# A change to a kernel

A Trainium2 kernel in raw Bass. Each change is traced through the code before it is run; then its result is given, and at the end why.

## The inputs

From the reference program:

~~~python
D_MODEL = 1024
BATCH = 1
SEQ = 256
DEPTH = 2
MEM_LEN = 256
HEAD_DIM = 64
SELF_WIDTH = 3 * D_MODEL // 4
N_MOBA_HEADS = SELF_WIDTH // HEAD_DIM
N_DIFF_HEADS = SELF_WIDTH // (2 * HEAD_DIM)
N_MEM_HEADS = 4
MEM_WIDTH = N_MEM_HEADS * HEAD_DIM
A_IN = 3 * SELF_WIDTH + MEM_WIDTH
B_IN = SELF_WIDTH + MEM_WIDTH
D_FF = 4 * D_MODEL
MOBA_BLOCK = 256
MOBA_TOPK = 3
Q_BLOCK = 128
MOBA_Q_CHUNK = 32
ROPE_THETA = 10000.0
EPS = 1e-6
NEG = -1e30
N_A_LAYERS = DEPTH // 2
N_B_LAYERS = DEPTH - N_A_LAYERS
DEPTH_2 = 1
CHUNK = 64
MIX_WIDTH = D_MODEL
A_WIDTH = MIX_WIDTH // 2
B_WIDTH = MIX_WIDTH - A_WIDTH
A_HEADS = A_WIDTH // HEAD_DIM
B_HEADS = B_WIDTH // HEAD_DIM
KV_LATENT = 128
IDX_HEADS = 4
IDX_DIM = 32
TOPK_MAX = 256
NUM_BUCKETS = 32
MAX_DISTANCE = 128
ROPE_BASE = 10000.0
RMS_EPS = 1e-6
GN_EPS = 1e-5
FFN_HIDDEN = ((-(-(8 * D_MODEL) // 3) + 255) // 256) * 256
IN_WIDTH = sum(IN_SIZES)
IN_OFFSETS = [int(o) for o in np.cumsum(IN_SIZES)[:-1]]
def setup_inputs(seed=0):
    out = dict(first_inputs(seed))
    for name, value in second_inputs(seed + 1).items():
        if name != "x":
            out[name + "_2"] = value
    return out
def setup_inputs(seed=0):
    import zlib
    import numpy as np
    out = dict(_drawn_inputs(seed))
    spreads = {}
    factors = {'a_lambda': 3.282,
     'a_mem_norm': 8.0,
     'kv_norm': 4.868,
     'b_norm_attn': 8.0,
     'b_mem_norm': 8.0,
     'q_norm_w_2': 8.0,
     'k_norm_w_2': 8.0,
     'kv_norm_w_2': 6.984,
     'rel_bias_2': 5.981,
     'ret_gn_w_2': 7.887,
     'ret_gn_b_2': 6.938,
     'norm2_w_2': 4.229}
    for name, (base, spread) in spreads.items():
        noise = np.random.default_rng([zlib.crc32(name.encode()), seed]).standard_normal(out[name].shape)
        drawn = base * np.exp(spread * noise) if base else spread * noise
        out[name] = __import__('jax').numpy.asarray(drawn.astype(out[name].dtype))
    for name, factor in factors.items():
        out[name] = (out[name] * factor).astype(out[name].dtype)
    return out
~~~

## The kernel

This version passes the check below. Parts that the changes do not touch are left out, as marked.

~~~python
from contextlib import ExitStack
import math
import numpy as np
import concourse.bass as bass
from concourse import mybir
F32 = mybir.dt.float32
F32R = mybir.dt.float32r
BF16 = mybir.dt.bfloat16
ACT = mybir.ActivationFunctionType
ALU = mybir.AluOpType
AX_X = mybir.AxisListType.X
P = 128
TOK = 256
NT = TOK // P
D = 1024
KT = D // P
DH = 64
COLS = 512
UK = 4
RING = 4
FRING = 3
AHEAD = 3
SELF = 768
# ... lines 24 to 36 left out
Q_QB, Q_KA, Q_IK, Q_C = 16, 20, 21, 22
# ... lines 38 to 42 left out
SMALL = 292
GAINS = ["a_mem_norm", "b_mem_norm", "a_norm_attn", "a_norm_mlp", "kv_norm", "b_norm_attn",
# ... lines 45 to 69 left out
def build(nc, A, out):
    UNITS = []
    def unit(w, rows, cols, nk=UK):
# ... lines 73 to 78 left out
        else:
            at, parts = 0, []
# ... lines 81 to 87 left out
    def chunk_units(w, cols):
        return [unit(w, h * UK * P, cols) for h in range(2)]
    STEPS = []
    count = Step()
    count.t, count.hi, count.chunk, count.s, count.o, count.item, count.resid = 0, 0, 0, 0, 0, 0, 0
    count.rstd, count.rope, count.exp, count.relu2, count.osq, count.ss = 0, 0, 0, 0, 0, 0
    count.decayed, count.w, count.dots = 0, 0, 0
    free = {}
    def add(kind):
        st = Step()
        st.kind = kind
        STEPS.append(st)
        return st
    ctx = ExitStack()
    with ctx:
# ... lines 103 to 106 left out
        raw = sb("raw", [P, RING, UK * COLS])
        whi = sb("whi", [P, RING, UK * COLS], F32R)
        wlo = sb("wlo", [P, RING, UK * COLS], F32R)
        x = sb("x", [P, NT, D])
        set_hi = [sb(f"set{i}_hi", [P, KT, TOK], F32R) for i in range(2)]
        set_lo = [sb(f"set{i}_lo", [P, KT, TOK], F32R) for i in range(2)]
        o_nat = sb("o_nat", [P, NT, D])
        zq = sb("zq", [P, 2, NT, COLS])
        rt = sb("rope_tmp", [P, 2, COLS])
        qk = sb("qk", [P, 24, TOK])
        v = sb("v", [P, NT, SELF])
        e = sb("e", [P, 2, COLS])
        wT = sb("wT", [P, 2, COLS])
        memkv = sb("memkv", [P, 2, COLS])
        rope1 = sb("rope1_sb", [P, NT, 4 * 32])
        rope2 = sb("rope2_sb", [P, NT, 4 * 32])
# ... lines 123 to 130 left out
        qkn = sb("qkn", [P, 2, DH])
        wukv = sb("wukv", [P, 2, DH])
        dec = sb("dec", [P, NT, 16])
        selmask = sb("selmask", [P, NT, TOK], BF16)
        stat = sb("stat", [P, STATS])
        newton = sb("newton", [P, 2, 16])
        minus_half = sb("minus_half", [P, 16])
        junk1 = sb("junk1", [P, P], BF16)
        rel8 = sb("rel8", [32, 8])
        mem_nat = o_nat
        hidden = zq[:, 0, :, :]
# ... lines 142 to 149 stand in the diff
        gn = zq[:, 0, :, :]
        junk = wT[:, :, :].rearrange("p a b -> p (a b)").bitcast(BF16).rearrange("p (t n) -> p t n", t=NT)
        lamrow = rt[:, 0, 0:256].rearrange("p (a b d) -> p a b d", a=2, b=2)
        lamprod = rt[:, 0, 256:384].rearrange("p (a d) -> p a d", a=2)
        onehot = e[0:32, 0, :]
        biasvec = e[0:8, 1, :]
        grow = [qk[0:len(group) * KT, 23 - i, 0:P] for i, group in enumerate((GAINS[:FIRST], GAINS[FIRST:]))]
        headq = qk[:, 0:16, :].rearrange("p (b c) n -> p b c n", c=2)
        ncol = [0]
        def col(n):
            ncol[0] += n
            assert ncol[0] <= STATS, ncol
            return stat[:, ncol[0] - n:ncol[0]]
        pb = lambda n: ctx.enter_context(nc.psum_tensor(n, [P, COLS], F32))
        Pb = [pb(f"proj{i}") for i in range(2)]
        Tb = [pb(f"turn{i}") for i in range(2)]
        Sb = [pb(f"score{i}") for i in range(2)]
# ... lines 167 to 177 left out
        chunk_evac = sem("chunk_evac")
# ... lines 179 to 194 left out
        sel_done = sem("sel_done")
        kava_done = sem("kava_done")
# ... lines 197 to 204 left out
        ob_done = sem("ob_done")
        sum_done = sem("sum_done")
# ... lines 207 to 228 left out
        def turn_operand(src, half, gains, ready, set_free, cols=None):
            st = add("turn_operand")
            st.src, st.half, st.gains, st.ready, st.set_free = src, half, gains, ready, set_free
            st.use, st.hi = [t_use(), t_use()], count.hi
            count.hi += 2
            return st.use
        split_next = [0]
        def split(u):
            while split_next[0] <= u:
                st = add("split")
                st.u = split_next[0]
                split_next[0] += 1
        def multiply(u, lhs, k0, use, bank, start, stop, hold=False, tiles=range(NT)):
            st = add("multiply")
            st.u, st.lhs, st.k0, st.use, st.bank, st.start = u, lhs, k0, use, bank, start
            st.stop, st.freed, st.tiles = stop, [free[bank, t] for t in range(NT)] if start else None, tiles
            if not hold:
                split(u + AHEAD)
        def multiply_around(action, *a):
            multiply(*a, hold=True, tiles=[0])
            done = action()
            multiply(*a, hold=True, tiles=[1])
            return done
        def half_around(action, us, h, lhs, use, bank="P"):
            done = multiply_around(action, us[h], lhs, UK * h, use, bank, h == 0, h == 1)
            split(us[h] + AHEAD)
            return done
        def evacuate(u, pieces, scale, slot_free=None, silu=False, bank="P"):
            st = add("evacuate")
            st.u, st.pieces, st.scale, st.chunk = u, pieces, scale, count.chunk
            st.slot_free, st.silu, st.bank = slot_free, silu, bank
            for t in range(NT):
                free[bank, t] = (chunk_evac, 2 * count.chunk + t + 1)
            count.chunk += 1
            return st
        def rope(slot, n, table):
            st = add("rope")
            st.slot, st.n, st.table, st.chunk, st.rope = slot, n, table, count.chunk, count.rope
            count.rope += 1
            return st
        def turn_heads(src, blocks, pieces, ready):
            st = add("turn_heads")
            st.src, st.blocks, st.pieces, st.ready = src, blocks, pieces, ready
            st.use = [t_use(), t_use()]
            return st.use
        LOW, HIGH, ALL = slice(0, DH), slice(DH, P), slice(0, P)
        tok = lambda t: slice(t * P, (t + 1) * P)
        def pairs(a, first, n):
            return [(ALL, slice(a, a + n), lambda t: qk[:, first:first + n, tok(t)])]
# ... lines 278 to 310 left out
        def mix(it):
            count.w += 1
            it.w = count.w
            st = add("mix")
            st.it = it
        def turn_weights(it):
            it.use = t_use()
            st = add("turn_weights")
            st.it = it
        def attend(it, vneed):
            it.o, it.o_free = o_use()
            it.vneed = vneed
            if it.kind == "diff":
                count.osq += 1
                it.osq = count.osq
            st = add("attend")
            st.it = it
            return it.o + 1
# ... lines 329 to 349 left out
        g_at = lambda name: GAINS.index(name) * KT
        zfree = [None, None]
# ... lines 352 to 360 left out
        def out_units(w, rows=(0, 512)):
            return [unit(w, r, [(c, COLS)]) for r in rows for c in (0, COLS)]
        def mul_chunk_half(us, h, lhs, uses, bank="P", mixed=()):
            multiply(us[h], lhs, UK * h, uses[h], bank, h == 0, h == 1, hold=True)
            for it in mixed:
                mix(it)
            split(us[h] + AHEAD)
# ... lines 368 to 384 left out
        def rope_ready(r):
            return lambda t: (rope_done, 2 * r + t + 1)
        ev = evacuate(memA[1], mem_pieces(0), rs_mem)
# ... lines 388 to 396 left out
        zfree[0] = mkA + 1
# ... lines 398 to 403 left out
        ev = evacuate(vm[1], [((0, 256), lambda t: v[:, t, 512:768]), ((256, 512), lambda t: zq[:, 0, t, 0:256])],
                      rs_x, slot_free=zfree[0])
# ... lines 406 to 410 left out
        zfree[1] = h_use[0] + 1
        multiply(v0[0], 0, 0, x1[0], "P", True, False, hold=True, tiles=[0])
        d = [diff_item(0, 0), diff_item(0, 1)]
        qm_use = turn_heads(zq[:, 0], [0, 1], heads(0, 6, 2), chunk_ready(ev.chunk))[-1]
        zfree[0] = qm_use + 1
        multiply(v0[0], 0, 0, x1[0], "P", True, False, hold=True, tiles=[1])
# ... lines 417 to 420 left out
        mul_chunk_half(v0, 1, 0, x1, mixed=(d[2], d[3]))
        ev = evacuate(v0[1], [((0, 512), lambda t: v[:, t, 0:512])], rs_x)
# ... lines 423 to 427 left out
        mul_chunk_half(qk1, 1, 0, x1, mixed=m[0:2])
# ... lines 429 to 433 left out
        mul_chunk_half(qk2, 0, 0, x1, mixed=m[2:4])
# ... lines 435 to 439 left out
        zfree[1] = h_use[1] + 1
# ... lines 441 to 444 left out
            multiply(memB[h], 1, UK * h, mB[h], "P", h == 0, h == 1, hold=True, tiles=[t])
# ... lines 446 to 448 left out
        zfree[0] = h_use[2] + 1
# ... lines 450 to 465 left out
        ev = evacuate(memB[1], mem_pieces(1), rs_mem, slot_free=zfree[1])
        memB_chunk = ev.chunk
        def finish_attention(w, items, o_half, last_qset_unit, oset, gain, vneed, around):
            ua, ub, uc, ud = out_units(w)
            o1 = turn_operand(o_nat, 0, [(None, oset, 0)], (o_evac, o_half), 2 * last_qset_unit + 2)[-1]
# ... lines 471 to 483 left out
            o2 = multiply_around(lambda: turn_operand(o_nat, 1, [(None, oset, UK)], (o_evac, o_all), 0)[-1],
                                 ub, oset, 0, o1, "S", True, False)
            return out_tail(ub, (uc, oset, UK, o2), (ud, oset, UK, o2), 1 - oset, gain), done
        def out_tail(u, third, fourth, xset, gain):
            multiply(*third, "P", False, True, hold=True)
            r = residual(0, "P", third[0], None)
            split(u + AHEAD)
            a = multiply_around(lambda: turn_operand(x, 0, [(gain, xset, 0)], (resid_done, r.r + 2), 0)[-1],
                                *fourth, "S", False, True)
            r = residual(1, "S", fourth[0], None)
            split(third[0] + AHEAD)
            return a, r
        def memory_keys():
            return turn_heads(zq[:, 1], [0, 1], mem_keys, chunk_ready(memB_chunk))[-1]
        (uses_a, r), mkB = finish_attention(A["a_w_out"][0], d[8:12], o8, qk2[1], 0, g_at("a_norm_mlp"), vneed,
                                            memory_keys)
        zfree[1] = mkB + 1
# ... lines 501 to 542 left out
        a0, r1, last = mlp_end(base, g_at("b_norm_attn"), sc)
# ... lines 544 to 552 left out
        xb = [a0, a1]
# ... lines 554 to 563 left out
        zfree[1] = qm_use + 1
        m = [mem_item(0, 0, qm_use, mkB), mem_item(0, 1, qm_use, mkB)]
        mul_chunk_half(k0, 1, 0, xk, mixed=(m[0], m[1]))
# ... lines 567 to 571 left out
        zfree[0] = q_use + 1
        memV = (chunk_evac, 2 * memB_chunk + 2)
        mul_chunk_half(kv1, 0, 0, xk, mixed=(m[2], m[3]))
        attend(m[0], memV); attend(m[1], memV); turn_weights(m[2]); turn_weights(m[3])
        k_use = turn_heads(zq[:, 1], [0, 1, 2, 3], pairs(0, 16, 4), rope_ready(r2_.rope))[-1]
        zfree[1] = k_use + 1
        attend(m[2], memV); attend(m[3], memV)
# ... lines 579 to 581 left out
        mul_chunk_half(kv1, 1, 0, xk, mixed=(c[0], c[1]))
        ev = evacuate(kv1[1], [((0, 256), lambda t: zq[:, 0, t, 0:256]), ((256, 512), lambda t: v[:, t, 0:256])],
                      rs_b, slot_free=zfree[0])
        v_first = (chunk_evac, 2 * ev.chunk + 2)
        r3_ = rope(0, 256, rope1)
        turn_weights(c[0]); turn_weights(c[1])
        c += [causal_item(1, 0), causal_item(1, 1)]
        mul_chunk_half(v1, 0, 0, xk, mixed=(c[2], c[3]))
        k2_use = turn_heads(zq[:, 0], [0, 1], pairs(0, 20, 2), rope_ready(r3_.rope))[-1]
        zfree[0] = k2_use + 1
        attend(c[0], v_first); attend(c[1], v_first); turn_weights(c[2]); turn_weights(c[3])
        c += [causal_item(2, 0), causal_item(2, 1)]
        mul_chunk_half(v1, 1, 0, xk, mixed=(c[4], c[5]))
        ev = evacuate(v1[1], [((0, 512), lambda t: v[:, t, 256:768])], rs_b)
        v_all = (chunk_evac, 2 * ev.chunk + 2)
        attend(c[2], v_first); attend(c[3], v_first); turn_weights(c[4]); turn_weights(c[5])
        c += [causal_item(3, 0), causal_item(3, 1)]
        attend(c[4], v_all); attend(c[5], v_all)
        mix(c[6]); mix(c[7]); turn_weights(c[6]); turn_weights(c[7])
        c += [causal_item(4, 0), causal_item(4, 1)]
        attend(c[6], v_all); o8 = attend(c[7], v_all)
        mix(c[8]); mix(c[9]); turn_weights(c[8]); turn_weights(c[9])
        c += [causal_item(5, 0), causal_item(5, 1)]
        mix(c[10]); mix(c[11])
        (uses_a, r), _ = finish_attention(A["b_w_out"][0], c[8:12], o8, q0[1], 1, g_at("b_norm_mlp"), v_all,
                                          lambda: None)
        st = add("late_loads")
        st.o, st.e = count.o, ITEMS[-1].exp + 1
        sc, base = mlp(A["b_w_up"][0], A["b_w_down"][0], 0, uses_a, r, g_at("b_norm_mlp"))
        a0, r1, last = mlp_end(base, g_at("norm1_w_2"), sc)
# ... lines 612 to 618 stand in the diff
        xb = [a0, a1]
# ... lines 620 to 641 stand in the diff
            st = add("index_scores")
            st.t, st.n, st.per, st.use, st.banks, st.dots = t, n, per, sn_use, [], count.dots
            st.m8, st.ind = col(8), col(4)
            for b in range(4 // per):
                count.dots += 1
                st.banks.append(s_use((dots_done, count.dots)))
            return st
        def retention_scores(p, after):
            st = add("retention_scores")
            st.p, st.use, st.banks, st.after = p, max(kb_use, qb_use), [], after
            for a in range(2):
                count.decayed += 1
                st.banks.append(s_use((decayed, count.decayed)))
        def retention_out(p):
            st = add("retention_out")
            st.p, st.need = p, vr_need
            st.o, st.o_free = o_use()
            return o_full, st.o + 1
        def idx_item(p, t):
            return scores("idx", p, t, p, qk[:, Q_KA, :], max(ka_use, qa_use))
        def select(ix, first, last):
            st = add("select")
            st.st, st.rounds = ix, (first, last)
        def step(kind, of):
# ... lines 666 to 753 stand in the diff
            n = 2 * FCHUNK
            parts = [(A[nm][0][h * UK * P:(h + 1) * UK * P, j * FCHUNK:(j + 1) * FCHUNK]
                      .rearrange("(k p) n -> p k n", p=P), slice(0, UK), slice(i * FCHUNK, (i + 1) * FCHUNK))
                     for i, nm in enumerate(("w_gate_2", "w_up_2"))]
            un = Step()
            un.n, un.nk, un.parts = n, UK, parts
            UNITS.append(un)
            return len(UNITS) - 1
        def unit_fdown(j):
            return unit(A["w_down_2"][0], j * FCHUNK, [(0, D)], nk=2)
# ... lines 764 to 768 left out
        use1 = multiply_around(lambda: turn_operand(x, 1, [(g_at("norm2_w_2"), 0, UK)], (resid_done, r.r + 2), 0)[-1],
                               fbase, 0, 0, uses_a, "O", True, False)
        split(fbase + AHEAD)
        rs_f = statistics(x, (resid_done, r.r + 2))
        multiply(fbase + 1, 0, UK, use1, "O", False, True)
        for t in range(NT):
            free["O", t] = (relu2_done, count.relu2 + t + 1)
        st = add("ffn")
        st.base, st.uset, st.hset, st.t0, st.hi0 = fbase, 1, 0, count.t, count.hi
        st.relu0, st.rs = count.relu2, rs_f
        st.freed = {b: [free[b, t] for t in range(NT)] for b in "PSO"}
        st = add("store")
        st.u, st.rs, st.r = len(UNITS) - 1, rs_f, count.resid
# ... lines 782 to 798 left out
        def _(sp):
# ... lines 800 to 837 left out
            def load_gains(group):
                names = (GAINS[:FIRST], GAINS[FIRST:])[group]
                for i, g in enumerate(names):
                    g_ap = A[g] if len(A[g].shape) == 1 else A[g][0]
                    sp.dma_start(grow[group][i * KT:(i + 1) * KT, :], g_ap.rearrange("(k p) -> k p", p=P))\
                      .then_inc(gains_landed[group], 16)
            def load_constants():
# ... lines 845 to 853 left out
                for dst, name in ((rope1, "rope1"), (rope2, "rope2"), (dec, "decays")):
                    sp.dma_start(dst[:], A[name].rearrange("(t p) n -> p t n", p=P)).then_inc(consts_landed, 16)
                sp.dma_start(onehot, A["bucket_onehot"]).then_inc(consts_landed, 16)
                sp.dma_start(rel8[:], A["rel_bias_2"]).then_inc(consts_landed, 16)
                sp.dma_start(wukv[:, 0, :], A["w_uk_2"][0]).then_inc(consts_landed, 16)
                sp.dma_start(wukv[:, 1, :], A["w_uv_2"][0]).then_inc(consts_landed, 16)
# ... lines 860 to 867 left out
            while u < N_UNITS:
                if u == 1:
                    load_memory(1)
                if u == 2:
                    sp.dma_start(x[:], A["x"][0].rearrange("(t p) n -> p t n", p=P)).then_inc(x_landed, 16)
# ... lines 873 to 883 left out
            last = STEPS[-1]
            for i, (half, t) in enumerate((c, t) for c in range(2) for t in range(NT)):
                sp.wait_ge(resid_done, last.r + i + 1)
# ... lines 887 to 890 left out
        def _(pool):
# ... lines 892 to 906 left out
            def inverse_of_sums(dst, ss, n, eps=EPS):
                sums[0] += 1
                pool.wait_ge(sum_done, sums[0])
                inverse_rms(dst, ss, n, eps).then_inc(inverse_done, 1)
            def do_rope(st):
                nh = st.n // DH
                for t in range(NT):
                    pool.wait_ge(chunk_evac, 2 * (st.chunk - 1) + t + 1)
                    if st.rope or t:
                        pool.wait_ge(rope_done, 2 * st.rope + t)
# ... lines 917 to 922 left out
                    for i in range(2):
                        sin = st.table[:, t, 64 + 32 * i:96 + 32 * i].unsqueeze(1).broadcast_to([P, nh, DH // 2])
                        last = pool.tensor_tensor(t2[:, :, i, :], zh[:, :, 1 - i, :], sin, ALU.mult)
# ... lines 926 to 928 left out
            for st in STEPS:
# ... lines 930 to 952 left out
                elif st.kind == "rope":
                    do_rope(st)
                elif st.kind == "statistics":
                    pool.wait_ge(ss_done, st.sums + 1)
                    ins = inverse_rms(st.rs, st.ss, D)
                    if st.what == "square":
                        behind(ins)
                        ins = pool.tensor_tensor(st.rs, st.rs, st.rs, ALU.mult)
                    ins.then_inc(rstd_done, 1)
                    if st.what == "final":
                        pool.wait_ge(ss_done, st.sums + 2)
                        behind(inverse_rms(st.r2, st.ss2, D))
                        pool.tensor_tensor(st.rs, st.rs, st.r2, ALU.mult).then_inc(rstd_done, 1)
# ... lines 966 to 971 left out
                elif st.kind == "query_norm":
                    pool.wait_ge(*st.after)
                    for t in range(NT):
                        pool.wait_ge(chunk_evac, 2 * st.chunk + t + 1)
                        pool.tensor_tensor(rt[:, t, :], zq[:, 0, t, :], zq[:, 0, t, :], ALU.mult).then_inc(qsq_done, 1)
# ... lines 977 to 990 stand in the diff
                    pool.wait_ge(yn_done, 1)
                    pool.wait_ge(*st.st.gate)
                    pool.wait_ge(gn_landed, 32)
                    behind(pool.tensor_tensor(y, y, gn[:, 0, :], ALU.mult))
                    behind(pool.tensor_tensor(y, y, gn[:, 1, :], ALU.add))
                    pool.tensor_tensor(y, y, zq[:, 1, 0, :], ALU.mult).then_inc(ob_done, 1)
        @block.scalar
        def _(act):
# ... lines 999 to 1009 left out
            def mlp_chunk(st, j, peel, last=False):
                u0 = st.base + 2 + AHEAD + (4 * peel)
                one = (lambda u: split_hi(u)) if isinstance(j, int) else (lambda u: split_hi_loop(u, j, peel, 4))
                one(u0)
                hidden_hi(st, j, UK, 2)
# ... lines 1015 to 1017 left out
                if last:
                    hidden_hi(st, j + 1, 0, 2)
                one(u0 + 3)
            def relu(multiplied, bank=Pb):
                for t in range(NT):
                    act.wait_ge(mul_done, multiplied + (t + 1))
                    act.activation(hidden[:, t, :], bank[t][:], ACT.Relu).then_inc(relu_done, 1)
            def ffn_chunk(st, j, peel):
                u0 = st.base + 2 + AHEAD + 3 * peel
# ... lines 1027 to 1038 left out
            def silu(st, multiplied, bank=Pb):
# ... lines 1040 to 1046 left out
            for st in STEPS:
# ... lines 1048 to 1080 left out
                elif st.kind == "evacuate":
                    act.wait_ge(rstd_done, st.scale.n_done)
                    for t in range(NT):
                        act.wait_ge(mul_done, 2 * st.u + t + 1)
                        if st.slot_free and t == 0:
                            act.wait_ge(t_full, st.slot_free)
# ... lines 1087 to 1089 left out
                        ins.then_inc(chunk_evac, 1)
# ... lines 1091 to 1128 left out
                elif st.kind == "late_loads":
                    act.wait_ge(o_evac, st.o)
                    act.dma_start(fgb, A["final_norm"].partition_broadcast(P)).then_inc(late_landed, 16)
# ... lines 1132 to 1135 left out
                elif st.kind == "gain_load":
                    act.wait_ge(t_full, st.free)
                    for i, g in enumerate(("ret_gn_w_2", "ret_gn_b_2")):
                        act.dma_start(gn[:, i, :], A[g][0].partition_broadcast(P)).then_inc(gn_landed, 16)
# ... lines 1140 to 1148 left out
                elif st.kind == "shared_kv":
# ... lines 1150 to 1154 left out
                    ins.then_inc(kava_done, 1)
# ... lines 1156 to 1161 left out
                elif st.kind == "ffn":
                    act.wait_ge(rstd_done, st.rs.n_done)
# ... lines 1164 to 1170 left out
        def _(pe):
# ... lines 1172 to 1189 left out
            def turn_gains(group):
                n = (FIRST, len(GAINS) - FIRST)[group] * KT
                pe.wait_ge(gains_landed[group], 16 * (n // KT))
                if group:
                    pe.wait_ge(gain_cols, 1)
                pe.transpose(Sb[gain_s[group] % 2][:, 0:n], grow[group], ident[0:n, 0:n]).then_inc(s_full, 1)
            def turn_bank(n, src, tiles):
                for i, k in enumerate(tiles):
                    for t in range(NT):
                        at = (i * NT + t) * P
# ... lines 1200 to 1203 left out
            def mlp_chunk(st, j, peel, first, last=False):
                u0 = st.base + 2 + 4 * peel
                at = lambda base, per: j * per + (base - per * peel)
                for h in range(2):
                    u = u0 + h
                    pe.wait_ge(lo_done, at(u + 1, 4))
                    for t in range(NT):
                        if h == 0 and first:
                            wait(st.freed["P"][t])
                        elif h == 0:
                            pe.wait_ge(relu2_done, at(st.relu0 + 2 * peel + t + 1, 2))
# ... lines 1215 to 1218 left out
                for c, b in enumerate("SO"):
                    u = u0 + 2 + c
                    pe.wait_ge(lo_done, at(u + 1, 4))
# ... lines 1222 to 1257 left out
            def ffn_chunk(st, j, peel, first, between=None):
                u0 = st.base + 2 + 3 * peel
                at = lambda base, per: j * per + (base - per * peel)
                for h in range(2):
                    u = u0 + h
                    pe.wait_ge(lo_done, at(u + 1, 3))
                    for t in range(NT):
                        if h == 0 and first:
                            wait(st.freed["P"][t])
                        elif h == 0:
                            pe.wait_ge(relu2_done, at(st.relu0 + 2 * peel + t + 1, 2))
# ... lines 1269 to 1272 left out
                pe.wait_ge(lo_done, at(u0 + 3, 3))
                ffn_down(st, u0 + 2, 0, first, False, between)
            for st in STEPS:
# ... lines 1276 to 1307 left out
                elif st.kind == "scores":
# ... lines 1309 to 1311 left out
                    if it.kind == "idx":
                        pe.wait_ge(sel_done, it.t + 1)
                        pe.wait_ge(bias_landed, 32)
                    S = Sb[it.s % 2]
# ... lines 1316 to 1340 left out
                elif st.kind == "attend":
# ... lines 1342 to 1346 left out
                    O = Ob[it.o % 2]
# ... lines 1348 to 1417 left out
        def _(dve):
# ... lines 1419 to 1432 left out
            def relu2(st, j, bank=Pb):
                for t in range(NT):
                    dve.wait_ge(relu_done, j * 2 + (st.relu0 + t + 1))
                    dve.tensor_tensor(hidden[:, t, :], hidden[:, t, :], bank[t][:], ALU.mult).then_inc(relu2_done, 1)
# ... lines 1437 to 1470 left out
            for st in STEPS:
# ... lines 1472 to 1525 left out
                elif st.kind == "scores":
                    it = st.it
                    dve.wait_ge(s_full, it.s + 1)
                    S = Sb[it.s % 2][:, 0:2 * it.n].rearrange("p (c n) -> p c n", c=2)
# ... lines 1530 to 1544 left out
                elif st.kind == "attend":
                    it = st.it
                    O = Ob[it.o % 2][:, 0:P]
                    at = it.pair * P + (SELF if it.kind == "mem" else 0)
# ... lines 1549 to 1560 left out
                elif st.kind == "residual":
                    if st.scale is not None:
                        dve.wait_ge(rstd_done, st.scale.n_done)
                    for t in range(NT):
                        dve.wait_ge(mul_done, 2 * st.u + t + 1)
                        xs = x[:, t, st.half * COLS:(st.half + 1) * COLS]
                        if st.scale is None:
                            ins = dve.tensor_tensor(xs, xs, bank_of[st.bank][t][:], ALU.add)
                        else:
                            ins = dve.scalar_tensor_tensor(out=xs, in0=bank_of[st.bank][t][:],
                                                           scalar=st.scale.rs[:, t:t + 1], in1=xs,
                                                           op0=ALU.mult, op1=ALU.add)
                        ins.then_inc(resid_done, 1)
                elif st.kind == "mlp":
# ... lines 1575 to 1578 left out
                    mlp_chunk(st, CHUNKS - 2, CHUNKS - 2, last=True)
                elif st.kind == "query_norm":
                    for t in range(NT):
                        dve.wait_ge(qsq_done, t + 1)
                        ins = dve.tensor_reduce(st.ss[:, 8 * t:8 * t + 8], heads_view(rt[:, t, :]), AX_X, ALU.add)
                    ins.then_inc(sum_done, 1)
                elif st.kind == "query_scale":
                    wait_inverse()
                    for t in range(NT):
                        z = heads_view(zq[:, 0, t, :])
                        dve.tensor_tensor(z, z, spread(st.st.rs[:, 8 * t:8 * t + 8], DH), ALU.mult).then_inc(qn_done, 1)
                elif st.kind == "small_norm":
                    for t in range(NT):
                        dve.wait_ge(chunk_evac, 2 * st.chunk + t + 1)
                        c = zs[:, t, 0:P]
                        ins = dve.tensor_tensor_reduce(sn[:, t, 2, :], c, c, 1.0, 0.0, ALU.mult, ALU.add,
                                                       st.ss[:, t:t + 1])
                    ins.then_inc(sum_done, 1)
                    for t in range(NT):
                        z = zs[:, t, :]
                        dve.tensor_copy(sn[:, t, 0, :], z[:, P:2 * P])
                        dve.tensor_copy(sn[:, t, 1, :].rearrange("p (r d) -> p r d", r=4),
                                        z[:, 2 * P:2 * P + 32].unsqueeze(1).broadcast_to([P, 4, 32]))
                    wait_inverse()
# ... lines 1603 to 1616 stand in the diff
                            ins = dve.scalar_tensor_tensor(out=sn[:, t, 0, c * DH:(c + 1) * DH], in0=sn[:, t, 1, 0:DH],
                                                           scalar=kv.rs[:, t:t + 1], in1=qkn[:, 0, :],
                                                           op0=ALU.mult, op1=ALU.mult)
                        ins.then_inc(ka_done, 1)
                elif st.kind == "index_sum":
                    ix = st.st
                    t, n = ix.t, ix.n
                    behind(dve.tensor_scalar(ix.ind, zs[:, t, 2 * P + 32:SMALL], IDX_W_SCALE, None, ALU.mult))
                    dve.wait_ge(dots_done, ix.dots + len(ix.banks))
                    sc = score[t]
# ... lines 1627 to 1634 left out
                    behind(dve.memset(sc[0:DH, n - DH:n], BELOW))
                elif st.kind == "select":
                    ix = st.st
                    t, n = ix.t, ix.n
                    bufs = [score[t], work[:, 0:n]]
# ... lines 1640 to 1642 left out
                    if st.rounds[1] == TOPK // MAX8:
                        dve.tensor_scalar(selmask[:, t, 0:n], bufs[0], TAKEN, NEG, ALU.not_equal, ALU.mult)\
                           .then_inc(sel_done, 1)
                elif st.kind == "retention_scores":
                    for a, (s, _) in enumerate(st.banks):
                        dve.wait_ge(s_full, s + 1)
                        n = TOK - a * P
                        dve.wait_ge(*st.after)
# ... lines 1651 to 1654 left out
                            ins = dve.scalar_tensor_tensor(out=dst[:, 0:P], in0=src[:, 0:P],
                                                           scalar=dec[:, a, 8 + h:9 + h], in1=tri[:], op0=ALU.mult,
                                                           op1=ALU.mult)
                            if n > P:
                                ins = dve.tensor_scalar(dst[:, P:n], src[:, P:n], dec[:, a, 8 + h:9 + h], None,
                                                        ALU.mult)
# ... lines 1661 to 1667 stand in the diff
                                                heads_view(Ob[st.o % 2][:, tok(t)], 2),
                                                spread(dec[:, t, 2 * st.p:2 * st.p + 2], DH), ALU.mult)
                    ins.then_inc(o_evac, 1)
                elif st.kind == "group_center":
                    dve.wait_ge(o_evac, st.o)
                    for t in range(NT):
                        y, mu = heads_view(o_nat[:, t, 512:1024]), st.mu[:, 8 * t:8 * t + 8]
# ... lines 1675 to 1686 stand in the diff
                        dve.tensor_tensor(y, y, spread(group.rs[:, 8 * t:8 * t + 8], DH), ALU.mult).then_inc(yn_done, 1)
                elif st.kind == "group_gate":
                    y = o_nat[:, 1, 512:1024]
                    dve.wait_ge(yn_done, 2)
                    dve.wait_ge(*st.st.gate)
                    dve.wait_ge(gn_landed, 32)
                    behind(dve.tensor_tensor(y, y, gn[:, 0, :], ALU.mult))
                    behind(dve.tensor_tensor(y, y, gn[:, 1, :], ALU.add))
                    dve.tensor_tensor(y, y, zq[:, 1, 1, :], ALU.mult).then_inc(ob_done, 1)
# ... lines 1696 to 1702 left out
                elif st.kind == "store":
                    dve.wait_ge(rstd_done, st.rs.n_done)
                    for i, (c, t) in enumerate((c, t) for c in range(2) for t in range(NT)):
                        dve.wait_ge(mul_done, 2 * st.u + i + 1)
                        xs = x[:, t, c * COLS:(c + 1) * COLS]
                        dve.scalar_tensor_tensor(out=xs, in0=bank_of["SO"[c]][t][:], scalar=st.rs.rs[:, t:t + 1],
                                                 in1=xs, op0=ALU.mult, op1=ALU.add).then_inc(resid_done, 1)
def kernel(**inputs):
# ... lines 1711 to 1718 left out
    out = nc.dram_tensor("out_0", (1, TOK, D), F32, kind="ExternalOutput").ap()
    build(nc, aps, out)
    return run_bass_kernel_spmd(nc, [arrays], core_ids=[0]).results[0]["out_0"]
~~~

## The check

Each version is built for the chip and then run in the instruction-level simulator with its race detector on. The run must end, and the outputs must be finite and agree with the reference within bounds. A version can fail by a data race, a semaphore race, a deadlock, NaN or inf, wrong values, a read of memory that it has not written, or a refusal by the build. The simulator fills memory that was never written with NaN and refuses most reads of bytes that still belong to an earlier tile. The race detector takes semaphore waits and drains, with what follows from them, as order. Queue order serves between TensorE's matmuls and transposes, except in the row-tile case below; on another engine it does not order a compute instruction's write after an earlier compute instruction's read, whatever the distance. It also counts as data races, when nothing orders them, two engines on one PSUM bank and 32-partition quadrant, reads included; two matmuls from different row tiles of one tiling mode into one bank and quadrant; and two Pool instructions in which different Q7 cores both read or both write the same 16 partitions, the cores being counted from each operand's start partition. A wait on an engine's compute instruction covers its earlier compute instructions. Most reads of SBUF or PSUM bytes last written under another tensor's name are refused, padding included.

## Change 1, to the kernel above

~~~diff
--- before.py
+++ after.py
@@ -142,8 +142,8 @@
         zs = o_nat[:, 0, 0:2 * SMALL].rearrange("p (t n) -> p t n", t=2)
         sn = o_nat[:, 1, 0:768].rearrange("p (t b n) -> p t b n", t=2, b=3)
         relu_dots = wT[:, :, :].rearrange("p a b -> p (a b)").rearrange("p (h n) -> p h n", h=4)
-        score = [o_nat[:, 0, 840:968], o_nat[:, 0, 584:840]]
-        work = o_nat[:, 1, 768:1024]
+        score = [o_nat[:, 0, SMALL + 4:SMALL + 4 + P], o_nat[:, 0, 0:TOK]]
+        work = wT[:, 1, COLS - TOK:COLS]
         btoep = [memkv[:, :, :].rearrange("p a b -> p (a b)").rearrange("p (h n) -> p h n", h=4),
                  set_lo[1][:, 0:4, :].bitcast(F32)]
         fgb = qk[:, 16:20, :].rearrange("p a b -> p (a b)")
@@ -612,7 +612,7 @@
         w = A["w_in_2"][0]
         sm = [unit(w, h * UK * P, [(512, SMALL)]) for h in range(2)]
         at = 512 + SMALL
-        kb, qa, qb, vb, gb = (chunk_units(w, [(c, COLS)]) for c in (at + COLS, 0, at, at + 2 * COLS, at + 3 * COLS))
+        kb, qb, vb, qa, gb = (chunk_units(w, [(c, COLS)]) for c in (at + COLS, at, at + 2 * COLS, 0, at + 3 * COLS))
         a1 = multiply_around(lambda: turn_operand(x, 1, [(g_at("norm1_w_2"), 0, UK)], (resid_done, r1.r + 2), 0)[-1],
                              sm[0], 0, 0, a0, "P", True, False)
         split(sm[0] + AHEAD)
@@ -620,22 +620,23 @@
         add("bias_load").u = last
         rs_2 = statistics(x, (resid_done, r1.r + 2), kind="final", factor=a1 + 1)
         mul_chunk_half(sm, 1, 0, xb)
-        mul_chunk_half(kb, 0, 0, xb, "O")
+        mul_chunk_half(kb, 0, 0, xb, "S")
         ev = evacuate(sm[1], [((0, SMALL), lambda t: zs[:, t, :])], rs_2)
         small = add("small_norm")
         small.chunk, small.ss, small.rs = ev.chunk, col(2), col(2)
-        mul_chunk_half(kb, 1, 0, xb, "O")
-        evacuate(kb[1], [((0, 512), lambda t: zq[:, 1, t, :])], rs_2, slot_free=zfree[1], bank="O")
+        mul_chunk_half(kb, 1, 0, xb, "S")
+        evacuate(kb[1], [((0, 512), lambda t: zq[:, 1, t, :])], rs_2, slot_free=zfree[1], bank="S")
         rk = rope(1, 512, rope2)
-        mul_chunk_half(qa, 0, 0, xb, "S")
+        mul_chunk_half(qb, 0, 0, xb, "O")
         INDEX_BLOCK = [8, 10, 9, 11]
         index_q = lambda h: (lambda t: qk[32 * h:32 * h + 32, INDEX_BLOCK[h]:INDEX_BLOCK[h] + 1, tok(t)])
         def turn_small():
             return turn_heads(sn[:, :, :, :].rearrange("p t b n -> p t (b n)"), [0, 1, 2],
                               [(slice(32 * h, 32 * h + 32), slice(0, 1), index_q(h)) for h in range(4)] +
                               pairs(1, Q_IK, 2), lambda t: (sn_done, t + 1))[-1]
-        sn_use = half_around(turn_small, qa, 1, 0, xb[1], "S")
-        ev = evacuate(qa[1], [((0, 512), lambda t: zq[:, 0, t, :])], rs_2, slot_free=zfree[0], bank="S")
+        sn_use = half_around(turn_small, qb, 1, 0, xb[1], "O")
+        evacuate(qb[1], [((0, 512), lambda t: zq[:, 0, t, :])], rs_2, slot_free=zfree[0], bank="O")
+        rq = rope(0, 512, rope2)
         def index_scores(t):
             n = P * (t + 1)
             per = COLS // n
@@ -666,88 +667,91 @@
             add(kind).st = of
         def tile(us, h, t, use):
             multiply(us[h], 0, UK * h, use[h], "P", h == 0, h == 1, hold=True, tiles=[t])
-        tile(qb, 0, 0, xb)
+        tile(vb, 0, 0, xb)
         i0 = index_scores(0)
         kava = add("shared_kv")
         kava.use, kava.s, kava.ss, kava.rs = sn_use, s_use((kava_done, 1)), col(2), col(2)
         va_need = (kava_done, 1)
         step("index_sum", i0)
-        step("shared_key_norm", kava)
-        qn = add("query_norm")
-        qn.chunk, qn.ss, qn.rs, qn.after = ev.chunk, col(16), col(16), rope_ready(rk.rope)(1)
-        tile(qb, 0, 1, xb)
-        split(qb[0] + AHEAD)
+        step("shared_key_sum", kava)
+        tile(vb, 0, 1, xb)
+        split(vb[0] + AHEAD)
         i1 = index_scores(1)
         kb_use = turn_heads(zq[:, 1], [0, 1, 2, 3], heads(0, 4, 4), rope_ready(rk.rope))[-1]
         zfree[1] = kb_use + 1
         step("index_sum", i1)
-        step("query_scale", qn)
-        tile(qb, 1, 0, xb)
+        tile(vb, 1, 0, xb)
         select(i0, 0, 4)
-        tile(qb, 1, 1, xb)
-        split(qb[1] + AHEAD)
-        evacuate(qb[1], [((0, 512), lambda t: zq[:, 1, t, :])], rs_2, slot_free=zfree[1])
-        rq = rope(1, 512, rope2)
+        step("shared_key_norm", kava)
+        tile(vb, 1, 1, xb)
+        split(vb[1] + AHEAD)
+        ev = evacuate(vb[1], [((0, 512), lambda t: v[:, t, 0:512])], rs_2)
+        vr_need = (chunk_evac, 2 * ev.chunk + 2)
+        qb_use = turn_heads(zq[:, 0], [0, 1, 2, 3], pairs(0, Q_QB, 4), rope_ready(rq.rope))[-1]
+        zfree[0] = qb_use + 1
+        retention_scores(0, rope_ready(rq.rope)(1))
+        tile(qa, 0, 0, xb)
+        r = retention_out(0)
+        retention_scores(1, r)
         select(i0, 4, 8)
+        tile(qa, 0, 1, xb)
+        split(qa[0] + AHEAD)
+        r = retention_out(1)
+        retention_scores(2, r)
         ka_use = turn_heads(sn[:, :, 0, :].rearrange("p t n -> p t n"), [0], pairs(0, Q_KA, 1),
                             lambda t: (ka_done, t + 1))[-1]
+        tile(qa, 1, 0, xb)
+        r = retention_out(2)
+        retention_scores(3, r)
+        select(i1, 0, 8)
+        tile(qa, 1, 1, xb)
+        split(qa[1] + AHEAD)
+        ev = evacuate(qa[1], [((0, 512), lambda t: zq[:, 0, t, :])], rs_2, slot_free=zfree[0])
+        qn = add("query_norm")
+        qn.chunk, qn.ss, qn.rs = ev.chunk, col(16), col(16)
+        qn.after = retention_out(3)
+        step("query_scale", qn)
+        group = add("group_center")
+        group.o, group.mu, group.va, group.rs = qn.after[1], col(16), col(16), col(16)
+        tile(gb, 0, 0, xb)
+        step("group_sum", group)
+        tile(gb, 0, 1, xb)
+        split(gb[0] + AHEAD)
+        tile(gb, 1, 0, xb)
         qa_use = turn_heads(zq[:, 0], [0, 1, 2, 3], heads(0, 0, 4), lambda t: (qn_done, t + 1))[-1]
         zfree[0] = qa_use + 1
         st = add("gain_load")
         st.free = zfree[0]
-        tile(vb, 0, 0, xb)
-        select(i1, 0, 4)
+        step("group_scale", group)
+        tile(gb, 1, 1, xb)
         d = [idx_item(0, 0), idx_item(1, 0)]
-        tile(vb, 0, 1, xb)
         mix(d[0]); mix(d[1])
-        split(vb[0] + AHEAD)
-        select(i1, 4, 8)
+        split(gb[1] + AHEAD)
+        evacuate(gb[1], [((0, 512), lambda t: zq[:, 1, t, :])], rs_2, slot_free=zfree[1], silu=True)
+        group.gate = (chunk_evac, 2 * count.chunk)
         turn_weights(d[0]); turn_weights(d[1])
+        d += [idx_item(2, 0), idx_item(3, 0)]
+        step("group_gate", group)
+        attend(d[0], va_need); attend(d[1], va_need)
+        mix(d[2]); mix(d[3])
+        ua, ub, uc, ud = out_units(A["w_out_2"][0], (512, 0))
+        o2 = turn_operand(o_nat, 1, [(None, 1, UK)], (ob_done, 2), 0)[-1]
+        turn_weights(d[2]); turn_weights(d[3])
         d += [idx_item(0, 1), idx_item(1, 1)]
-        attend(d[0], va_need); attend(d[1], va_need)
-        tile(vb, 1, 0, xb)
-        mix(d[2]); mix(d[3]); turn_weights(d[2]); turn_weights(d[3])
-        d += [idx_item(2, 0), idx_item(2, 1)]
         attend(d[2], va_need); attend(d[3], va_need)
-        tile(vb, 1, 1, xb)
-        mix(d[4]); mix(d[5])
-        split(vb[1] + AHEAD)
-        ev = evacuate(vb[1], [((0, 512), lambda t: v[:, t, 0:512])], rs_2)
-        vr_need = (chunk_evac, 2 * ev.chunk + 2)
-        turn_weights(d[4]); turn_weights(d[5])
-        d += [idx_item(3, 0), idx_item(3, 1)]
+        multiply(ua, 1, UK, o2, "P", True, False, hold=True, tiles=[0])
+        mix(d[4]); mix(d[5]); turn_weights(d[4]); turn_weights(d[5])
+        d += [idx_item(2, 1), idx_item(3, 1)]
         attend(d[4], va_need); attend(d[5], va_need)
-        qb_use = turn_heads(zq[:, 1], [0, 1, 2, 3], pairs(0, Q_QB, 4), rope_ready(rq.rope))[-1]
-        zfree[1] = qb_use + 1
-        tile(gb, 0, 0, xb)
+        multiply(ua, 1, UK, o2, "P", True, False, hold=True, tiles=[1])
         mix(d[6]); mix(d[7]); turn_weights(d[6]); turn_weights(d[7])
-        retention_scores(0, rope_ready(rq.rope)(1))
+        split(ua + AHEAD)
+        multiply(ub, 1, UK, o2, "S", True, False, hold=True, tiles=[0])
         attend(d[6], va_need)
         o_a = attend(d[7], va_need)
-        tile(gb, 0, 1, xb)
-        split(gb[0] + AHEAD)
-        r = retention_out(0)
-        retention_scores(1, r)
         o1 = turn_operand(o_nat, 0, [(None, 1, 0)], (o_evac, o_a), 0)[-1]
-        tile(gb, 1, 0, xb)
-        r = retention_out(1)
-        retention_scores(2, r)
-        tile(gb, 1, 1, xb)
-        split(gb[1] + AHEAD)
-        evacuate(gb[1], [((0, 512), lambda t: zq[:, 1, t, :])], rs_2, slot_free=zfree[1], silu=True)
-        r = retention_out(2)
-        retention_scores(3, r)
-        ua, ub, uc, ud = out_units(A["w_out_2"][0])
-        last = multiply_around(lambda: retention_out(3), ua, 1, 0, o1, "P", True, False)
-        group = add("group_center")
-        group.o, group.mu, group.va, group.rs = last[1], col(16), col(16), col(16)
-        group.gate = (chunk_evac, 2 * count.chunk)
-        step("group_scale", group)
-        split(ua + AHEAD)
-        step("group_gate", group)
-        o2 = multiply_around(lambda: turn_operand(o_nat, 1, [(None, 1, UK)], (ob_done, 2), 0)[-1],
-                             ub, 1, 0, o1, "S", True, False)
-        uses_a, r = out_tail(ub, (uc, 1, UK, o2), (ud, 1, UK, o2), 0, g_at("norm2_w_2"))
+        multiply(ub, 1, UK, o2, "S", True, False, hold=True, tiles=[1])
+        uses_a, r = out_tail(ub, (uc, 1, 0, o1), (ud, 1, 0, o1), 0, g_at("norm2_w_2"))
         fbase = len(UNITS)
         gate_up = lambda j: [unit_gate(j, h) for h in range(2)]
         def unit_gate(j, h):
@@ -977,14 +981,14 @@
                     inverse_of_sums(st.rs, st.ss, DH)
                 elif st.kind == "small_norm":
                     inverse_of_sums(st.rs, st.ss, P)
-                elif st.kind == "shared_key_norm":
+                elif st.kind == "shared_key_sum":
                     inverse_of_sums(st.st.rs, st.st.ss, DH)
                 elif st.kind == "group_center":
                     for t in range(NT):
                         pool.wait_ge(yc_done, t + 1)
                         y = o_nat[:, t, 512:1024]
                         pool.tensor_tensor(rt[:, t, :], y, y, ALU.mult).then_inc(ysq_done, 1)
-                elif st.kind == "group_scale":
+                elif st.kind == "group_sum":
                     inverse_of_sums(st.st.rs, st.st.va, DH, GN_EPS)
                 elif st.kind == "group_gate":
                     y = o_nat[:, 0, 512:1024]
@@ -1603,14 +1607,15 @@
                     for t in range(NT):
                         dve.scalar_tensor_tensor(out=sn[:, t, 2, :], in0=zs[:, t, 0:P], scalar=st.rs[:, t:t + 1],
                                                  in1=kvn[:], op0=ALU.mult, op1=ALU.mult).then_inc(sn_done, 1)
+                elif st.kind == "shared_key_sum":
+                    dve.wait_ge(kava_done, 1)
+                    for t in range(NT):
+                        ka = sn[:, t, 1, 0:DH]
+                        ins = dve.tensor_tensor_reduce(sn[:, t, 2, 0:DH], ka, ka, 1.0, 0.0, ALU.mult, ALU.add,
+                                                       st.st.ss[:, t:t + 1])
+                    ins.then_inc(sum_done, 1)
                 elif st.kind == "shared_key_norm":
                     kv = st.st
-                    dve.wait_ge(kava_done, 1)
-                    for t in range(NT):
-                        ka = sn[:, t, 1, 0:DH]
-                        ins = dve.tensor_tensor_reduce(sn[:, t, 2, 0:DH], ka, ka, 1.0, 0.0, ALU.mult, ALU.add,
-                                                       kv.ss[:, t:t + 1])
-                    ins.then_inc(sum_done, 1)
                     wait_inverse()
                     for t in range(NT):
                         for c in range(2):
@@ -1661,7 +1666,6 @@
                         ins.then_inc(decayed, 1)
                 elif st.kind == "retention_out":
                     dve.wait_ge(o_full, st.o + 1)
-                    dve.wait_ge(sel_done, 2)
                     for t in range(NT):
                         at = 512 + st.p * P
                         ins = dve.tensor_tensor(heads_view(o_nat[:, t, at:at + P], 2),
@@ -1675,12 +1679,14 @@
                         behind(dve.tensor_reduce(mu, y, AX_X, ALU.add))
                         behind(dve.tensor_scalar(mu, mu, 1.0 / DH, None, ALU.mult))
                         dve.tensor_tensor(y, y, spread(mu, DH), ALU.subtract).then_inc(yc_done, 1)
-                elif st.kind == "group_scale":
+                elif st.kind == "group_sum":
                     group = st.st
                     for t in range(NT):
                         dve.wait_ge(ysq_done, t + 1)
                         ins = dve.tensor_reduce(group.va[:, 8 * t:8 * t + 8], heads_view(rt[:, t, :]), AX_X, ALU.add)
                     ins.then_inc(sum_done, 1)
+                elif st.kind == "group_scale":
+                    group = st.st
                     wait_inverse()
                     for t in range(NT):
                         y = heads_view(o_nat[:, t, 512:1024])
~~~

### Trace

1. Hunks in order.
   - `score`, `work`: `score[0]` = o_nat[:,0,296:424], `score[1]` = o_nat[:,0,0:256], `work` = wT[:,1,256:512].
   - Unit order: sm, kb, qb, vb, qa, gb.
   - kb moves from bank O to S. qb takes O and zq slot 0, with its rope there. qa moves to P.
   - The schedule is reordered: retention runs before the index attention, and o2 (retention half) is turned before o1. `out_units` takes rows (512, 0).
   - Pool renames: `shared_key_sum`, `group_sum`. DVE splits the same two steps in sum and norm/scale.
   - DVE `retention_out` loses `dve.wait_ge(sel_done, 2)`.

2. `score` against `zs`. zs[0] is o_nat[:,0,0:292] and zs[1] is 292:584. `score[0]` covers zs[1] columns 4:132; `score[1]` covers zs[0] columns 0:256. The index weights `zs[:, t, 2 * P + 32:SMALL]` lie at 288:292 and 580:584, outside both. The other printed readers are in small_norm: `c = zs[:, t, 0:P]`, the two copies and the `scalar_tensor_tensor`. DVE queue order does not protect a later write from those reads. index_sum waits `dots_done`; the dots read qk through `sn_use`, whose turn is ready on `(sn_done, t + 1)`, and `sn_done` is incremented by the last small_norm read of each tile. The wait covers earlier DVE work, so both tiles are read before i0 writes `score[0]`.

3. `work` against `relu_dots`. `relu_dots` is flat wT as 4 x 256, so head 3 is exactly `work`. For t=1, n=256, all four heads are live until index_sum(i1). The order is index_sum(i0), index_sum(i1), then select(i0,0,4), the first writer of `work`. index_sum ends in `behind(dve.memset(...))`, and `behind` is used throughout to hold the next DVE instruction until the last is done; its body is not printed. ACT's relu writes precede through `dots_done`. Later wT writers are turn_weights of d[0], behind the scores step of d[0], a DVE step after select(i1,0,8). `junk`, also in wT, has printed uses only outside this window.

4. Does retention's decayed output sit in wT beside `work`? `dst` is left out. It waits `st.after`: rope done for p=0, then `o_full` of the previous retention_out. Those are the guards of `rt`, and `query_norm`, which writes `rt`, now waits `retention_out(3)`. Were it wT instead, a=0 needs 512 columns and a=1 needs 2 x 128 = 256, leaving 256:512 of row 1 free in a packed layout.

5. The removed `sel_done` wait. retention_out(p) writes o_nat[:,t,512+128p:640+128p]. Scores end at 424 and `work` left o_nat, so selection no longer overlaps it. For t=0, p=0 covers 512:640, meeting zs[1] at 512:584 with the weights at 580:584; index_sum(i1) read those under `behind`, earlier. For t=1, p=0 covers 512:640 = sn[1,1], holding ka, and p=1 covers 640:768 = sn[1,2].

6. Is ka still needed then? `shared_key_norm` reads `sn[:, t, 1, 0:DH]` and comes before retention_scores(0) on DVE. retention_out(0) waits `o_full`, whose matmul consumes the decayed scores produced by DVE after that read; that PE wait is in left-out lines, but the data flow is the unchanged one. So ka is read first. The PE turn of ka reads sn[1,0] = 384:512, below 512. sn[:,t,2] was read by turn_small before `kava_done`, and is scratch afterwards.

7. Could va live in sn[:,t,1,64:128]? shared_kv's lines are left out. In the passing version idx(1,1) writes o_nat[:,1,128:256], over sn[0,1], before items (2,0) to (3,1) attend; va there would be destroyed, so it is elsewhere. It is not in v[:,:,0:512] either, since the passing version evacuated vb there before the remaining attends.

8. Index attends write o_nat[:,0,0:512], over both scores. Attend(d[0]) waits `o_full`; PE needed the scores step of d[0], which follows select(i1) on DVE. The final score reads are therefore complete, although the item with t=0 itself waits only `sel_done` 1. Writes into o_nat[:,1,0:512] come after ka's turn, which the index scores need.

9. Sum and inverse counters. sum_done order on DVE: small_norm, shared_key_sum, query_norm, group_sum. Pool's `inverse_of_sums` order: the same four. DVE's wait_inverse order: small_norm, shared_key_norm, query_scale, group_scale. No new order between sums and waits appears.

10. Cycle at query_norm? `add("query_norm")` precedes `qn.after = retention_out(3)` in STEPS, so DVE blocks on `qsq_done` before its own retention_out(3). Pool needs `o_full` from PE; PE needs retention_scores(3) from DVE, earlier, and the O bank freed by retention_out(1), earlier. PE does not need DVE past query_norm. Pool proceeds, DVE reduces, then evacuates. group_center then waits its own `o_evac`, and Pool writes `rt` only after `yc_done`, which covers DVE's query_norm reduction. No cycle.

11. Banks. kb in S starts after `free["S"]` and both tiles evacuate through chunk_evac before index_scores(0) takes S; turn_small and small_norm take no S between. qb in O evacuates before retention_out(0). `s_use` and `o_use` are left out; the old order already put index scores after qa in S and attends after kb in O. P runs vb, qa, gb, ua, each start behind the previous evacuation. ub in S starts after d[6] and d[7] scores were added and mixed.

12. Unit order. Consumption is sm0, sm1, kb0, kb1, qb0, qb1, vb0, vb1, qa0, qa1, gb0, gb1, ua, ub, uc, ud, equal to creation. Tiles go 0 then 1, so `mul_done` at 2u+t+1 stays right. Splits: `split(qa[1] + AHEAD)` reaches ua, `gb[0]` ub, `gb[1]` uc, `ua` ud, and out_tail continues from ub.

13. Output product. Rows 512: ua, ub use set 1 from UK with o2 (retention half, `ob_done` 2). Rows 0: uc, ud use k0=0 with o1. Columns 0 go to P, columns 512 to S. o2 writes set_lo[1][:,4:8]; `btoep[1]` is set_lo[1][:,0:4], still needed by d[6] and d[7]. o1, which overwrites it, waits `o_evac` of d[7], beyond all index scores.

14. zq. Slot 0: qb, turned; qa waits `zfree[0]` = qb_use+1; gn waits qa_use+1. Slot 1: kb, then gb waiting kb_use+1. `rq = rope(0, 512, rope2)` directly follows its evacuation, so `st.chunk - 1` names qb. qk targets: kb headq 4..7 = blocks 8..15 after index scores, qb 16..19, ka 20, qa 0..7, all disjoint among live data. `fgb` in 16..19 was consumed by rs_2, which qb's evacuation waits for.

15. Group steps: Pool's group_gate and DVE's keep `yn_done`, `gate` and `gn_landed`; `group.gate` is set after gb's evacuate, so it names gb. `ob_done` reaches 2 with both halves done.

16. Weighing: nothing found fails. The riskiest new access is retention_out(0) writing over sn[1,1] and the tail of zs[1] without `sel_done`; `dve.wait_ge(o_full, st.o + 1)` closes it, since that output follows DVE's decayed scores. What remains open is only in unprinted slot helpers. The forecast is a pass.

Verdict before the run: it passes the check (chance of passing: 83 in 100).

### Result

The version passed the check.

## Why change 1 passed

A near version deadlocked:

~~~text
DeadlockException: Deadlock detected!
simulate(): machine quiescent with 9 timeline(s) still parked — deadlock:
  Core 0: DVE waits for an instruction of its own.
  The program has branches, so an instruction said to be still to come may never run.
  Core 0: DVE is stuck at I-7025 (TensorTensor, kernel.py:1672): sel_done (Sem128) is 0 and must be >= 2. DVE I-7053 (TensorScalarPtr, kernel.py:1649) would add 1, but comes 18 instructions after this wait, on the same engine; 1 more instruction would add to it.
[cut]
~~~

From that version to this one:

~~~diff
--- before.py
+++ after.py
@@ -143,6 +143,6 @@
         sn = o_nat[:, 1, 0:768].rearrange("p (t b n) -> p t b n", t=2, b=3)
         relu_dots = wT[:, :, :].rearrange("p a b -> p (a b)").rearrange("p (h n) -> p h n", h=4)
-        score = [o_nat[:, 0, 840:968], o_nat[:, 0, 584:840]]
-        work = o_nat[:, 1, 768:1024]
+        score = [o_nat[:, 0, SMALL + 4:SMALL + 4 + P], o_nat[:, 0, 0:TOK]]
+        work = wT[:, 1, COLS - TOK:COLS]
         btoep = [memkv[:, :, :].rearrange("p a b -> p (a b)").rearrange("p (h n) -> p h n", h=4),
                  set_lo[1][:, 0:4, :].bitcast(F32)]
@@ -1667,5 +1667,4 @@
                 elif st.kind == "retention_out":
                     dve.wait_ge(o_full, st.o + 1)
-                    dve.wait_ge(sel_done, 2)
                     for t in range(NT):
                         at = 512 + st.p * P
~~~

Retention now runs before selection ends, so the score and work buffers were most exposed. At their old places, `o_nat[:, 0, 840:968]`, `o_nat[:, 0, 584:840]` and `o_nat[:, 1, 768:1024]`, they lay inside columns 512:1024, which the four retention_out steps fill for both tiles. `dve.wait_ge(sel_done, 2)` kept retention out until selection was over, and the old order issued it after the last select.

The near version kept those places and that wait. Its DVE stopped with sel_done at 0, needing 2, while the first increment came 18 instructions later on DVE itself: that is `.then_inc(sel_done, 1)` in select. In the new order retention_out(0) precedes `select(i0, 4, 8)`, so DVE waited for its own later instructions. The message says the same: "DVE waits for an instruction of its own."

This version drops the wait and makes it needless. The scores go to columns 296:424 and 0:256, and `work` goes to `wT[:, 1, COLS - TOK:COLS]`, so the writes of retention_out meet none of them. What retention_out(0) still overwrites, the ka copy in `sn` and the tail of `zs`, DVE has read earlier; `dve.wait_ge(o_full, st.o + 1)` orders those reads, because the matmul behind it needs decayed scores that DVE made later.

The trace in hindsight. Step 5 decided it: scores end at 424 and `work` has left `o_nat`, so the removed wait guarded nothing more. Steps 2, 3 and 6 supply the reads of `zs`, `relu_dots` and ka that must come first. Recounted: `score[0]` is `zs[1]` columns 4:132, the weights sit at 288:292 and 580:584, head 3 of `relu_dots` is `work`, and `sn[1,1]` is 512:640.

Step 4 guessed where `dst` lies, step 7 inferred only where va does not lie, and steps 3 and 11 rested on the unprinted `behind`, `s_use` and `o_use`. The pass settles those doubts for the simulator's check, not for the chip.

To carry over. When steps are reordered on one engine, check that no wait left there depends on an increment that the same engine issues after it; if such a wait is removed, list the buffers it guarded and confirm that each has moved or was read under another ordered wait.
